# A change to a kernel

A Trainium2 kernel in Tile for eight cores. Each change is traced through the code before it is run; then its result is given, and at the end why.

## The inputs

From the reference program:

~~~python
D_MODEL = 1024
BATCH = 1
SEQ = 256
DEPTH = 2
MIX_WIDTH = D_MODEL
ATT_WIDTH = MIX_WIDTH // 2
FOURIER_WIDTH = MIX_WIDTH - ATT_WIDTH
N_HEADS = 8
HEAD_DIM = ATT_WIDTH // (2 * N_HEADS)
V_HEAD_DIM = 2 * HEAD_DIM
N_FGROUPS = 4
FGROUP_DIM = FOURIER_WIDTH // N_FGROUPS
IN_COLS = 3 * ATT_WIDTH + FOURIER_WIDTH
D_FF = ((8 * D_MODEL + 3 * 256 - 1) // (3 * 256)) * 256
Q_BLOCK = 128
LN_EPS = 1e-5
SUBLN_EPS = 1e-5
ALPHA = (2.0 * DEPTH) ** 0.25
BETA = (8.0 * DEPTH) ** -0.25
LAMBDA_STD = 0.1
DEPTH_2 = 1
N_ATTN_HEADS = 8
HEAD_DIM_2 = 64
ATTN_WIDTH = N_ATTN_HEADS * HEAD_DIM_2
N_CONV_GROUPS = 8
CONV_GROUP_DIM = 64
CONV_WIDTH = N_CONV_GROUPS * CONV_GROUP_DIM
CONV_KSIZE = 3
D_FF_2 = 2816
N_SUBLAYERS = 3
N_MOD = 3
EPS = 1e-6
FFN_RES_WEIGHT = 0.5
MIX_IN_WIDTH = 3 * CONV_WIDTH + 3 * ATTN_WIDTH + 2 * D_MODEL
_drawn_inputs = setup_float32
def setup_float32(seed=0):
    out = dict(first_inputs(seed))
    for name, value in second_inputs(seed + 1).items():
        if name != "x":
            out[name + "_2"] = value
    return out
def setup_float32(seed=0):
    import zlib
    import numpy as np
    out = dict(_drawn_inputs(seed))
    spreads = {}
    factors = {'ln_in_g': 4.515,
     'ln_in_b': 3.253,
     'lam_params': 4.548,
     'subln_g': 8.0,
     'b_f': 8.0,
     'ln1_g': 3.511,
     'ln1_b': 3.409,
     'ln2_g': 3.604,
     'ln2_b': 3.498,
     'norm1_g_2': 8.0,
     'norm2_g_2': 7.262,
     'b_merge_2': 8.0,
     'norm3_g_2': 64.0,
     'final_g_2': 7.961,
     'w_attn_out_2': 3.144}
    for name, (base, spread) in spreads.items():
        noise = np.random.default_rng([zlib.crc32(name.encode()), seed]).standard_normal(out[name].shape)
        drawn = base * np.exp(spread * noise) if base else spread * noise
        out[name] = __import__('jax').numpy.asarray(drawn.astype(out[name].dtype))
    for name, factor in factors.items():
        out[name] = (out[name] * factor).astype(out[name].dtype)
    return out
def setup_inputs():
    return {k: jnp.asarray(v).astype(jnp.bfloat16) for k, v in setup_float32(0).items()}
~~~

## The kernel

This version passes the check below. Parts that the changes do not touch are left out, as marked.

~~~python
import math
import numpy as np
import ml_dtypes
import concourse.bass as bass
from concourse import mybir
BF = mybir.dt.bfloat16
HF = mybir.dt.float16
F32 = mybir.dt.float32
I32 = mybir.dt.int32
ALU = mybir.AluOpType
ACT = mybir.ActivationFunctionType
AX = ("core_a", "core_b", "hbm")
ALPHA = 4.0 ** 0.25
NG = 2
N = 16
TG = 128
MF = [(0, 128), (128, 128), (224, 128)]
MAGIC = float(0x5F3759DF)
def input_shard_spec():
    return {
        "x": (None, AX, None),
        "w_f": (None, ("core_a", "core_b"), None, "hbm"),
# ... lines 23 to 33 left out
def _bf(a):
    return np.ascontiguousarray(np.asarray(a, np.float32).astype(ml_dtypes.bfloat16))
def _hf(a):
    return np.ascontiguousarray(np.asarray(a, np.float32).astype(np.float16))
def kernel(tc, ins, outs):
    nc = tc.nc
    out = outs[0]
    V, S, T, SY, GP = nc.vector, nc.scalar, nc.tensor, nc.sync, nc.gpsimd
    GROUPS = [list(range(8))]
# ... lines 43 to 65 left out
    with tc.sbuf_pool(name="w", bufs=1) as wp, tc.sbuf_pool(name="a", bufs=2) as ap, tc.sbuf_pool(name="a1", bufs=1) as a1, \
            tc.psum_pool(name="ps", bufs=1) as pp:
        def wt(shape, name, dt=BF):
            return wp.tile(shape, dt, name=name)
        def ps_mm(shape, dt=F32):
            return pp.tile(shape, dt, tag="mm", bufs=4, name="psmm")
        def ps_y(shape, dt=F32):
            return pp.tile(shape, dt, tag="y", bufs=2, name="psy")
        def ps_s(shape, dt=F32):
            return pp.tile(shape, dt, tag="s", bufs=2, name="pss")
        S.preload_act_table_set("natural_log_exp_and_others")
        xo = [ap.tile([N, 1024], BF, name=f"xo{j}", tag="part", bufs=2) for j in range(NG)]
# ... lines 78 to 87 left out
        ident, i32, i16, i64, iahi, ialo = (cm[:, k] for k in range(6))
# ... lines 89 to 93 left out
        wz = wt([128, 512], "wz")
# ... lines 95 to 109 left out
        win, wo, wg, wu, wd = {}, {}, {}, {}, {}
        loads = []
        def dyn(ap3, off, n):
            return ap3[:, :, bass.ds(pid * n + off, n)]
        def colsrc(t):
            return t.rearrange("(c p) f -> p c f", p=128)
        def q_load(dst, src, us):
            loads.append((dst, src, us))
# ... lines 118 to 128 left out
        def load_win(l):
            src = colsrc(ins["w_in"][l])
            q_load(win[l][0][:, :, 0:64], lambda: dyn(src, 0, 64), 0.73)
            q_load(win[l][0][:, :, 64:128], lambda: dyn(src, 1024, 64), 0.73)
            q_load(win[l][1][:], lambda: dyn(src, 512, 64), 0.73)
            for c in (0, 4):
                q_load(win[l][2][:, c:c + 4], lambda c=c: src[:, c:c + 4, bass.ds((pid // 2) * 128 + 1536, 128)], 0.73)
        def load_wo(l):
            src = ins["w_o"][l]
            q_load(wo[l][0:64, :].bitcast(BF), lambda: src[bass.ds(pid * 64, 64), :], 0.4)
            q_load(wo[l][64:128, :].bitcast(BF), lambda: src[bass.ds(pid * 64 + 512, 64), :], 0.4)
# ... lines 140 to 170 left out
        def q_prm(src, r0, n, c0=0, w=128):
            GP.dma_start(out=prow[r0:r0 + n, c0:c0 + w], in_=src)
# ... lines 173 to 209 left out
        for dst, off, n in ((wmB[:, :, 0:64], 1536, 64), (wmC[:, :, 0:64], 2048, 64),
                            (wmB[:, :, 64:128], 2560, 64), (wmC[:, :, 64:128], 0, 64),
                            (wmA[:, :, 0:64], 512, 64), (wmA[:, :, 64:128], 1024, 64),
                            (wmGa[:], 3072, 128), (wmGb[:], 4096, 128)):
            q_load(dst, lambda off=off, n=n: dyn(msrc, off, n), 0.73 if n == 64 else 1.46)
        q_load(wca[0:64], lambda: ins["w_conv_out_2"][0].rearrange("(r p) d -> p r d", p=64), 0.73)
        q_load(wca[64:128], lambda: ins["w_attn_out_2"][0].rearrange("(r p) d -> p r d", p=64), 0.73)
# ... lines 217 to 219 left out
        SYNC = mybir.DependencyInfo(mybir.DependencyClass.Sync, mybir.DependencyReason.DATA)
        def pump1(after=None):
            dst, src, us = loads[state["i"]]
            state["i"] += 1
            d = SY.dma_start(out=dst, in_=src())
            if after is not None:
                tc.add_manual_dep(d.ins, after.ins.name, SYNC, reason="pace loads")
            return us
        def pump(us, after=None):
            while us > 0 and state["i"] < len(loads):
                us -= pump1(after)
        def pump_to(n, after=None):
            while state["i"] < n:
                pump1(after)
        P = wt([128, 128], "P", F32)
        def pv(c0):
            return P[:, c0:c0 + 8]
        def bc(a):
            return a.unsqueeze(2).to_broadcast([128, 8, N])
        def bcn(a):
            return a.unsqueeze(1).to_broadcast([128, 8, N])
# ... lines 241 to 249 left out
        E = mybir.EngineType
        with tc.collective(replica_groups=GROUPS, shared_outs=shared, sems=45) as cc, \
                tc.manual_schedule(engines={E.PE, E.Activation, E.DVE, E.Pool, E.SP}):
            semi = iter(cc.sems)
            def gather(dst, src, pat):
                s = next(semi)
                inc = cc.remote_dma_broadcast_einops(dst, src, remote_sem=s, repeat=pat)
                cc.wait_inc(s, inc, acquire=[dst])
            def ag_x(i, j, xb):
                gather(Xb[i][:, :, j, :], xb.rearrange("p c n -> p (c n)"), "R p f -> S p R f")
            def ag_r(i, j, r):
                gather(Rr[i % 4][:, j], r, "R p n -> S p R n")
            def rows(i, j):
                return Rr[i % 4][:, j].rearrange("p s n -> p (s n)")
            def rs(i, j, part):
                s = next(semi)
                inc = cc.remote_dma_broadcast_einops(Rb[i][j][:], part, remote_sem=s,
                                                     rearrange="R p S f -> S p R f")
                cc.wait_inc(s, inc, acquire=[Rb[i][j][:]])
            def warm(n):
                ps = ps_mm([128, 512])
                for _ in range(n):
                    T.matmul(ps[:], lhsT=wz[:, 0:128], rhs=wz[:], start=True, stop=True)
            def sumres(res):
                ps = ps_s([128, 8, N])
                o = ps[:].rearrange("p c n -> p (c n)")
                hi, lo = (r.rearrange("p c n -> p (c n)") for r in res)
                T.matmul(o, lhsT=iahi, rhs=hi, start=True, stop=False, skip_group_check=True)
                T.matmul(o, lhsT=ialo, rhs=hi, start=False, stop=False, skip_group_check=True)
                T.matmul(o, lhsT=iahi, rhs=lo, start=False, stop=False, skip_group_check=True)
                return ps
            def sumr(i, j, st, ps=None):
                fresh = ps is None
                if fresh:
                    ps = ps_s([128, 8, N])
                o = ps[:].rearrange("p c n -> p (c n)")
                for r in range(8):
                    T.matmul(o, lhsT=st, rhs=Rb[i][j][:, r, :], start=(r == 0 and fresh), stop=(r == 7),
                             skip_group_check=True)
                return ps[:]
            def new_h():
                return ap.tile([128, 8, N], F32, name="h", bufs=6)
            def new_xb():
                return ap.tile([128, 8, N], HF, name="xb", bufs=6)
            def new_t():
                return ap.tile([128, 8, N], F32, name="hc", bufs=4)
            def tt(o, a, b, op):
                return V.tensor_tensor(o, a, b, op)
            def mean8(*srcs, tag=ps_mm):
                st = tag([128, len(srcs), N])
                for k, src in enumerate(srcs):
                    for c in range(8):
                        T.matmul(st[:, k, :], lhsT=ones, rhs=src[:, c], start=(c == 0), stop=(c == 7))
                return [st[:, k, :] for k in range(len(srcs))]
            def square(y):
                yb = ap.tile([128, 8, N], BF, name="yb1")
                S.activation(yb[:], y, ACT.Square)
                return yb
            def rinv(st, eps, k=0):
                n, w = st.shape
                r = ap.tile([n, w], F32, name="ln_r", bufs=4)
                S.activation(r[:], st, ACT.Ln, bias=eps[0:n, :])
                bias = {"bias": lnr[k][0:n, :]} if k else {}
                return r, S.activation(r[:], r[:], ACT.Exp, scale=-0.5, **bias)
            H = [None, None]
            def gpt(o, a, b, op):
                return GP.tensor_tensor(o, a, b, op)
            def split_h(j, t):
                hi, lo = new_xb(), new_xb()
                GP.tensor_copy(hi[:], t[:])
                gpt(lo[:], t[:], hi[:], ALU.subtract)
                H[j] = (hi[:], lo[:])
            def ln_first(ys, g, b, pumpB):
                ymr = []
                for j in range(NG):
                    y = ys[j]
                    yb2 = ap.tile([128, 2, 8, N], BF, name="yb2")
                    S.copy(yb2[:, 0], y)
# ... lines 328 to 331 left out
                    m2 = ap.tile([128, N], F32, name="ln_m2")
                    S.activation(m2[:], stm, ACT.Square)
                    m = ap.tile([128, N], F32, name="ln_m")
                    S.copy(m[:], stm)
                    var = ap.tile([128, N], F32, name="ln_var")
                    V.scalar_tensor_tensor(var[:], stq, 1e-5, m2[:], ALU.add, ALU.subtract)
                    r = ap.tile([128, N], F32, name="ln_r", bufs=4)
# ... lines 339 to 346 left out
                    if j == 1:
                        pump(pumpB, last)
                    ymr.append((t, xb))
                warm(6)
                for prm in prms[2:]:
                    q_prm(*prm)
                for j in range(NG):
                    t, xb = ymr[j]
                    mh, = mean8(xb[:])
                    tt(t[:], t[:], bcn(mh), ALU.subtract)
                    gpt(t[:], t[:], bc(b), ALU.add)
                    split_h(j, t)
            def ln_hop(i, st, g, bcen, pumpB, seq, fill0=None, fill1=None, cen=None, mid=(None, None)):
                res = [sumres(h) for h in H]
                if cen is not None:
                    csum(("d", cen, 0), wd[cen][0], V)
                    for k in (1, 2):
                        csum(("d", cen, k), wd[cen][k])
                if fill0:
                    fill0()
                hs = [None, None]
                def head(j):
                    y = sumr(i, j, st, res[j])
                    xb = new_xb()
                    tt(xb[:], y, bc(g), ALU.mult)
                    ag_x(i + 1, j, xb[:])
                    if mid[j]:
                        mid[j]()
                    hs[j] = [xb, new_t(), y, square(y)]
                def keep(j):
                    tt(hs[j][1][:], hs[j][2], bc(g), ALU.mult)
                def tail(j):
                    xb, t, y, yb = hs[j]
                    st, mg = mean8(yb[:], xb[:])
                    r, last = rinv(st, eps5, 5)
                    ag_r(i + 1, j, r[:])
                    if j == 1:
                        pump(pumpB, last)
                    tt(t[:], t[:], bcn(mg), ALU.subtract)
                    def post():
                        gpt(t[:], t[:], bcn(r[:]), ALU.mult)
                        gpt(t[:], t[:], bc(bcen), ALU.add)
                        split_h(j, t)
                    posts.append(post)
                posts = []
                def finish():
                    tail(1)
                    return posts
                head(0)
                head(1)
                keep(0)
                keep(1)
                if cen is not None:
                    for k in range(3):
                        csub(("d", cen, k), wd[cen][k], V)
                if fill1:
                    fill1()
                tail(0)
                if seq:
                    return finish
                return finish()
            pump_to(n_start)
            xt = [pp.tile([128, 8, N], BF, tag="s", bufs=2, name="pss") for _ in range(NG)]
            for j in range(NG):
                for c in range(8):
                    T.transpose(xt[j][:, c, :], xo[j][:, c * 128:(c + 1) * 128], cb16[0:16, 0, 0:16])
            P0 = wt([128, 16], "P0", F32)
            pt = ps_mm([128, 128], BF)
            T.transpose(pt[:, 0:16], prow0[:], cb16[0:16, 0, 0:16])
            V.tensor_copy(P0[:], pt[:, 0:16])
            ln_first([x[:] for x in xt], P0[:, 0:8], P0[:, 8:16], 11.5)
            ABt = wt([128, 2, 128], "AB", HF)
            AB = [ABt[:, l] for l in range(2)]
            neglam, subg = [wt([128, 1], f"nl{l}", F32) for l in range(2)], [wt([64, 1], f"sg{l}", F32) for l in range(2)]
            def prep_ab():
                p = ps_mm([128, 2, 2, 64])
                for l in range(2):
                    T.matmul(p[:, l, 0], lhsT=C128, rhs=wf[:, l], start=True, stop=True)
                    T.matmul(p[:, l, 1], lhsT=S128, rhs=wf[:, l], start=True, stop=True)
                return lambda: S.copy(ABt[:], p[:].rearrange("p l a b -> p l (a b)"))
            le = wt([128, 4], "le", F32)
            def prep_lam():
                lp = wt([128, 2, 2, 32], "lp", F32)
                for l in range(2):
                    V.tensor_tensor(lp[:, l], lamr[:, l, 0::2], lamr[:, l, 1::2], ALU.mult)
                ls = wt([128, 4], "ls", F32)
                V.reduce_sum(ls[:], lp[:].rearrange("p l a d -> p (l a) d"), axis=mybir.AxisListType.X)
                S.activation(le[:], ls[:], ACT.Exp)
            def prep_lam2():
                for l in range(2):
                    li = 0.8 - 0.6 * math.exp(-0.3 * l)
                    V.scalar_tensor_tensor(neglam[l][:], le[:, 2 * l + 1:2 * l + 2], -li, le[:, 2 * l:2 * l + 1], ALU.add, ALU.subtract)
            PM = wt([128, 4], "PM", F32)
            def prep_pm():
                pt = ps_mm([128, 4], BF)
                T.transpose(pt[:], prowM[:], cb16[0:4, 0, 0:4])
                V.tensor_copy(PM[:], pt[:])
                for l in range(2):
                    li = 0.8 - 0.6 * math.exp(-0.3 * l)
                    V.tensor_scalar(subg[l][:], PM[0:64, 2 + l:3 + l], 1.0 - li, None, ALU.mult)
            P16 = wt([128, 128], "P16", HF)
            P5 = wt([128, 48], "P5", F32)
            bcen = wt([128, 48], "bcen", F32)
            def prep_p():
                pt = ps_mm([128, 128], BF)
                T.transpose(pt[:], prow[:], identb)
                def copies():
                    V.tensor_copy(P[:], pt[:])
                    V.tensor_copy(P16[:], P[:])
                    V.tensor_scalar(P5[:], P[:, 16:64], 2.0 ** -5, None, ALU.mult)
                return copies
            def prep_p2():
                pm = ps_y([128, 48])
                T.matmul(pm[:], lhsT=ones, rhs=P16[:, 32:80], start=True, stop=True)
                bm = wt([128, 6], "bm", F32)
                return lambda: prep_p3(pm, bm)
            def prep_p3(pm, bm):
                V.reduce_sum(bm[:], pm[:].rearrange("p (a c) -> p a c", c=8), axis=mybir.AxisListType.X)
                V.tensor_tensor(bcen[:].rearrange("p (a c) -> p a c", c=8), P[:, 32:80].rearrange("p (a c) -> p a c", c=8),
                                bm[:].unsqueeze(2).to_broadcast([128, 6, 8]), ALU.subtract)
            def center_sum(w, acc):
                b = w.bitcast(BF)
                S.activation(b, b, ACT.Identity, accum_out=acc)
            cacc = {}
            def csum(key, w, eng=None):
                n = w.shape[0]
                cacc[key] = wt([n, 1], f"cacc{len(cacc)}", F32)
                if eng is V:
                    V.reduce_sum(cacc[key][:], w.bitcast(BF), axis=mybir.AxisListType.X)
                else:
                    center_sum(w, cacc[key][:])
            def csub(key, w, eng):
                acc, b = cacc[key][:], w.bitcast(BF)
                if eng is S:
                    S.mul(acc, acc, -1.0 / 1024)
                    S.activation(w, b, ACT.Identity, bias=acc)
                elif eng is GP:
                    GP.tensor_scalar(acc, acc, 1.0 / 1024, None, ALU.mult)
                    GP.tensor_tensor(w, b, acc.to_broadcast([w.shape[0], 1024]), ALU.subtract)
                else:
                    V.tensor_scalar(acc, acc, 1.0 / 1024, None, ALU.mult)
                    V.tensor_scalar(w, b, acc, None, ALU.subtract)
            NB = 64
            def bias_mm(pb, cols, v):
                for k, (get, n) in cols:
                    for c in range(8):
                        T.matmul(pb[0:n, k, :], lhsT=get(c), rhs=v[:, c:c + 1].to_broadcast([128, NB]), start=(c == 0), stop=(c == 7))
            Bf = {}
            def ffn_bias_steps(l, v, half):
                w = (wg, wu)[half][l]
                pb = ps_mm([128, 3, NB])
                for m, (m0, mf) in enumerate(MF):
                    bias_mm(pb, [(m, (lambda c: w[c // 2][:, c % 2, m0:m0 + mf], mf))], v)
                    yield
                B = ap.tile([128, 3], F32, name=f"Bf{half}")
                V.tensor_copy(B[:], pb[:, :, 0])
                Bf[l, half] = B
                yield
            def ffn_bias(l, v, half):
                for _ in ffn_bias_steps(l, v, half):
                    pass
            def nat(a, j):
                return a.rearrange("p (s j n) -> p s j n", s=8, j=2)[:, :, j, :]
            def proj1(ps, w, X, ncol, j):
                for c in range(8):
                    m = T.matmul(nat(ps, j), lhsT=w[:, c, 0:ncol], rhs=X[:, :, j, c * N:(c + 1) * N],
                                 start=(c == 0), stop=(c == 7))
                return m
            BANKS = ((0, 3), (3, 6), (6, 8))
            def part_mm(srcs, ws, allocs):
                ys = [al([128, c1 - c0, TG]) for al, (c0, c1) in zip(allocs, BANKS)]
                last = len(srcs) - 1
                for y, (c0, c1) in zip(ys, BANKS):
                    for m in range(len(srcs)):
                        for c in range(c0, c1):
                            T.matmul(y[:, c - c0, :], lhsT=ws[m][:, c * 128:(c + 1) * 128], rhs=srcs[m],
                                     start=(m == 0 and c == c0), stop=(m == last), skip_group_check=True)
                return ys
            def part_send(i, j, ys):
                part = ap.tile([128, 8, 8, N], HF, name="part", tag="part", bufs=2)
                for y, (c0, c1), cp in zip(ys, BANKS, (S.copy, V.tensor_copy, S.copy)):
                    last = cp(part[:, :, c0:c1, :], y[:].rearrange("p c (s n) -> p s c n", s=8))
                rs(i, j, part[:].rearrange("p s c n -> p s (c n)"))
                if j == 1:
                    pump(GAP.get(i, 0.0), last)
                return last
            GAP = {0: 0.1, 2: 0.1, 5: 0.1}
            YA, YB = (ps_y, ps_y, ps_s), (ps_mm, ps_mm, ps_mm)
            def ffn(i, l, fin=None, posts=()):
                X = Xb[i]
                lns = lnsc[1 if l == "b" else 0]
                bg = Bf[l, 0]
                def mms(ps, w, j):
                    for m, (m0, mf) in enumerate(MF):
                        for c in range(8):
                            T.matmul(ps[0:mf, m, :].rearrange("p (s n) -> p s n", s=8), lhsT=w[c // 2][:, c % 2, m0:m0 + mf],
                                     rhs=X[:, :, j, c * N:(c + 1) * N], start=(c == 0), stop=(c == 7))
                def scale_r(t, ps, j):
                    V.tensor_tensor(t[:], ps[:], rows(i, j).unsqueeze(1).to_broadcast([128, 3, TG]), ALU.mult)
                def silu1(g, j):
                    t = ap.tile([128, 3, TG], F32, name="tg")
                    gc = ap.tile([128, 3, TG], F32, name="gc")
                    scale_r(t, g, j)
                    for m in range(3):
                        V.tensor_scalar(gc[:, m], t[:, m], bg[:, m:m + 1], -40.0, ALU.add, ALU.max)
                    S.activation(gc[:], gc[:], ACT.Exp, scale=-1.0)
                    S.activation(gc[:], gc[:], ACT.Ln, bias=one1[:])
                    S.activation(gc[:], gc[:], ACT.Exp, scale=-1.0, bias=lns[:])
                    return gc, t
                def silu2(gct):
                    gc, t = gct
                    gpt(t[:], t[:], bg[:].unsqueeze(2).to_broadcast([128, 3, TG]), ALU.add)
                    for ms in (slice(0, 2), slice(2, 3)):
                        gpt(gc[:, ms], t[:, ms], gc[:, ms], ALU.mult)
                def glu(gct, u, j):
                    bu = Bf[l, 1]
                    gc, t = gct[0], ap.tile([128, 3, TG], F32, name="tu_")
                    act = ap.tile([128, 3, TG], HF, name="act")
                    scale_r(t, u, j)
                    for m in range(3):
                        V.scalar_tensor_tensor(act[:, m], t[:, m], bu[:, m:m + 1], gc[:, m], ALU.add, ALU.mult)
                    return [act[:, m, :] for m in range(3)]
                wdl = wd[l]
                gA = ps_mm([128, 3, TG])
                if l == 0:
                    ada_in()
                    csum(("o", 1), wo[1][:])
                    csub(("o", 1), wo[1][:], V)
                for p in posts:
                    p()
                mms(gA, wg[l], 0)
                if fin:
                    for p in fin():
                        p()
                cA = silu1(gA, 0)
                silu2(cA)
                gB = ps_mm([128, 3, TG])
                mms(gB, wg[l], 1)
                cB = silu1(gB, 1)
                uA = ps_mm([128, 3, TG])
                mms(uA, wu[l], 0)
                aA = glu(cA, uA, 0)
                uB = ps_mm([128, 3, TG])
                mms(uB, wu[l], 1)
                silu2(cB)
                aB = glu(cB, uB, 1)
                ysA = part_mm(aA, wdl, YA)
                part_send(i, 0, ysA)
                ysB = part_mm(aB, wdl, YB)
                part_send(i, 1, ysB)
            bt = wt([128, 80], "bt", F32)
            ca = wt([128, 8], "ca", HF)
            mo = wt([128, 9], "mo", F32)
            mod = wt([128, 9, 8], "mod", F32)
            Gm, gatem = [wt([128, 8], f"G{k}", F32) for k in range(3)], [mod[:, 3 * k + 2] for k in range(3)]
            shm = [mod[:, 3 * k] for k in range(3)]
            sh16 = wt([128, 3, 8], "sh16", HF)
            gG = [wt([128, 8], f"gG{k}", F32) for k in range(3)]
            Gs = [wt([128, 8], f"Gs{k}", F32) for k in range(3)]
            ct = wt([128, 8], "ct", F32)
            def ada_in():
                pt = ps_mm([128, 128], BF)
                T.transpose(pt[:, 0:72], brow[0:72, :], cb16[0:72, 0, 0:72])
                T.transpose(pt[:, 72:80], crow[0:8, :], cb16[0:8, 0, 0:8])
                S.copy(bt[:], pt[:, 0:80])
                V.tensor_scalar(ct[:], pt[:, 72:80], -40.0, None, ALU.max)
                S.activation(ct[:], ct[:], ACT.Exp, scale=-1.0)
                S.activation(ct[:], ct[:], ACT.Ln, bias=one1[:])
                S.activation(ct[:], ct[:], ACT.Exp, scale=-1.0)
                gpt(ca[:], ct[:], bt[:, 72:80], ALU.mult)
            def ada_mm(ms):
                pm = ps_mm([128, len(ms), NB])
                for k, m in enumerate(ms):
                    for c in range(8):
                        T.matmul(pm[:, k, :], lhsT=wada[c // 2][:, c % 2, m * 128:(m + 1) * 128],
                                 rhs=ca[:, c:c + 1].to_broadcast([128, NB]), start=(c == 0), stop=(c == 7))
                return lambda: V.tensor_copy(mo[:, ms[0]:ms[-1] + 1], pm[:, :, 0])
            def ada_out():
                V.tensor_tensor(mod[:].rearrange("p a c -> p (a c)"), Ab[:].rearrange("p r m -> p (r m)"), bt[:, 0:72], ALU.add)
                V.tensor_copy(sh16[:], mod[:, 0::3])
                V.scalar_tensor_tensor(Gm[0][:], mod[:, 1], 1.0, pv(80), ALU.add, ALU.mult)
            def ada_out2():
                for k in (1, 2):
                    V.scalar_tensor_tensor(Gm[k][:], mod[:, 3 * k + 1], 1.0, pv(80 + 8 * k), ALU.add, ALU.mult)
                for k in range(3):
                    V.tensor_scalar(Gs[k][:], Gm[k + 1][:] if k < 2 else pv(104), 2.0 ** -8, None, ALU.mult)
                for k in range(3):
                    V.tensor_tensor(gG[k][:], gatem[k], Gs[k][:], ALU.mult)
            Bm1 = wt([128, 3], "Bm1", F32)
            def mix_bias(k0, k1):
                pb = ps_mm([128, 3, NB])
                wqv, wk, wuu = win[1]
                bias_mm(pb, [(k, (lambda c, w=w: w[:, c, :], n)) for k, (w, n) in enumerate(((wk, 64), (wqv, 128), (wuu, 128)))][k0:k1],
                        P16[:, 64:72])
                if k0 == 0:
                    bmix.append(lambda: [V.tensor_copy(Bm1[0:64, 0:1], pb[0:64, 0:1, 0]), V.tensor_copy(Bm1[:, 1:2], pb[:, 1:2, 0])])
                else:
                    bmix.append(lambda: V.tensor_copy(Bm1[:, 2:3], pb[:, 2:3, 0]))
            bmix = []
            def mix1(hop, l, Bm=None, fin=None):
                X = Xb[hop]
                wqv, wk, wuu = win[l]
                pss = [[ps_y([128, 256]) for _ in range(2)], [ps_s([128, 256]) for _ in range(2)]]
                pqv, pk, pu = ps_mm([128, 256]), ps_mm([64, 256]), ps_mm([128, 256])
                qT = a1.tile([64, 256], HF, name="qT")
                kT = a1.tile([64, 256], HF, name="kT")
                vT = a1.tile([128, 256], HF, name="vT")
                uT = a1.tile([128, 256], HF, name="uT")
                tk, tq, tu = (a1.tile([n, 256], F32, name=f"t{k}") for k, n in (("k", 64), ("q", 128), ("u", 128)))
                qscale = -(32.0 ** -0.5)
                def scaled(t, ps, j):
                    V.tensor_tensor(nat(t[:], j), nat(ps[:], j), Rr[hop % 4][0:t.shape[0], j], ALU.mult)
                for f in bmix if l else ():
                    f()
                for j in range(NG):
                    proj1(pk[:], wk, X, 64, j)
                    if j == 0 and fin:
                        posts = fin()
                    proj1(pqv[:], wqv, X, 128, j)
                    if l == 1:
                        proj1(pu[:], wuu, X, 128, j)
                        scaled(tk, pk, j)
                        S.activation(nat(kT[:], j), nat(tk[:], j), ACT.Identity, bias=Bm[0:64, 0:1])
                        scaled(tq, pqv, j)
                        V.tensor_scalar(nat(qT[:], j), nat(tq[0:64], j), Bm[0:64, 1:2], qscale, ALU.add, ALU.mult)
                        scaled(tu, pu, j)
                        gpt(nat(uT[:], j), nat(tu[:], j), Bm[:, 2:3].unsqueeze(2).to_broadcast([128, 8, N]), ALU.add)
                for qb in range(2):
                    for cp in range(2):
                        T.matmul(pss[qb][cp][:], lhsT=ident, rhs=sd[:, qb, :], start=True, stop=False,
                                 skip_group_check=True)
                if l == 0:
                    proj1(pu[:], wuu, X, 128, 0)
                    S.mul(qT[:], pqv[0:64, :], qscale)
                    V.tensor_copy(kT[:], pk[:])
                    csum(("o", 0), wo[0][:])
                    prep_lam()
                else:
                    gpt(vT[64:128, :], tq[64:128], Bm[64:128, 1:2].to_broadcast([64, 256]), ALU.add)
                    for p in posts:
                        p()
                for qb in range(2):
                    for cp in range(2):
                        T.matmul(pss[qb][cp][:], lhsT=qT[32 * cp:32 * cp + 32, qb * 128:(qb + 1) * 128],
                                 rhs=kT[32 * cp:32 * cp + 32, :], start=False, stop=True, skip_group_check=True)
                if l == 0:
                    proj1(pu[:], wuu, X, 128, 1)
                mx = a1.tile([128, 4], F32, name="mx")
                sm = a1.tile([128, 4], F32, name="sm")
                e = a1.tile([128, 2, 2, 256], HF, name="e", tag="u1")
                D = a1.tile([128, 4, 128], HF, name="D", tag="u2")
                rr = a1.tile([128, 4], F32, name="rr")
# ... lines 699 to 704 left out
                if l == 0:
                    csub(("o", 0), wo[0][:], GP)
                    prep_lam2()
                else:
                    adac = ada_mm(range(0, 3))
                aT = a1.tile([128, 2, 2, 128], HF, name="aT", tag="u3")
                v = a1.tile([128, 2, 64], HF, name="v")
                uab = a1.tile([128, 2, 128], HF, name="uab")
                def pvt_mm():
                    pvt = ps_mm([128, 2, 64], HF)
                    for tb in range(2):
                        T.transpose(pvt[:, tb, :], vT[64:128, tb * 128:(tb + 1) * 128], cm[64:128, 0, 64:128])
                    return pvt
                def pf_mm():
                    pf = ps_y([128, 2, 128])
                    for tb in range(2):
                        T.matmul(pf[:, tb, :], lhsT=uT[:, tb * 128:(tb + 1) * 128], rhs=AB[l], start=True, stop=True)
                    return pf
                def pf2_mm():
                    pf2 = ps_y([128, 256])
                    k = 0
                    for ab in range(2):
                        for tb in range(2):
                            T.matmul(pf2[64:128, :], lhsT=uab[:, tb, ab * 64:(ab + 1) * 64], rhs=cs[:, 2 * ab + tb, :],
                                     start=(k == 0), stop=(k == 3))
                            k += 1
                    return pf2
                def pa_mm(pa, qb):
                    for kb in range(2):
                        for cp in range(2):
                            T.matmul(pa[:, kb, :], lhsT=e[:, qb, cp, kb * 128:(kb + 1) * 128],
                                     rhs=D[:, 2 * qb + cp, :], start=(cp == 0), stop=(cp == 1))
                def dscale(eng, k):
                    if k % 2:
                        V.tensor_scalar(D[:, k, :], ident, rr[:, k:k + 1], neglam[l][:], ALU.mult, ALU.mult)
                    elif eng is V:
                        V.tensor_scalar(D[:, k, :], ident, rr[:, k:k + 1], None, ALU.mult)
                    else:
                        S.mul(D[:, k, :], ident, rr[:, k:k + 1])
                V.reciprocal(rr[:, 0:2], sm[:, 0:2])
                dscale(V, 0)
                dscale(V, 1)
                pa0 = ps_mm([128, 2, 128])
                if l == 1:
                    pvt = pvt_mm()
                    pf = pf_mm()
                    pa_mm(pa0, 0)
                    pa1 = ps_mm([128, 2, 128])
                    adac2 = ada_mm(range(3, 6))
                    V.tensor_copy(v[:], pvt[:])
                    V.tensor_copy(uab[:], pf[:])
                else:
                    pa_mm(pa0, 0)
                    V.tensor_copy(vT[64:128, :], pqv[64:128, :])
                    V.tensor_copy(uT[:], pu[:])
                    pvt = pvt_mm()
                    pa1 = ps_mm([128, 2, 128])
                    abc = prep_ab()
                V.reciprocal(rr[:, 2:4], sm[:, 2:4])
                dscale(S, 2)
                dscale(V, 3)
                pa_mm(pa1, 1)
                if l == 0:
                    abc()
                V.tensor_copy(aT[:, 0], pa0[:])
                S.copy(aT[:, 1], pa1[:])
                if l == 0:
                    V.tensor_copy(v[:], pvt[:])
                    pf = pf_mm()
                    V.tensor_copy(uab[:], pf[:])
                else:
                    pf2 = pf2_mm()
                    adac()
                    adac2()
                af = a1.tile([128, 256], HF, name="af")
                osq = a1.tile([64, 256], BF, name="osq")
                orr = a1.tile([64, 256], F32, name="orr")
                po = ps_mm([64, 256])
                for qb in range(2):
                    for kb in range(2):
                        T.matmul(po[:, qb * 128:(qb + 1) * 128], lhsT=v[:, kb, :], rhs=aT[:, qb, kb, :],
                                 start=(kb == 0), stop=(kb == 1))
                S.activation(osq[:], po[:], ACT.Square)
                pst = ps_s([64, 256])
                T.matmul(pst[:], lhsT=cb16[0:64, 1, 0:64], rhs=osq[:], start=True, stop=True)
                if l == 0:
                    pf2 = pf2_mm()
                    prep_pm()
                    pcopy = prep_p()
                else:
                    S.activation(af[64:128, :], pf2[64:128, :], ACT.Identity, bias=PM[64:128, l:l + 1])
                    adac3 = ada_mm(range(6, 9))
                S.activation(orr[:], pst[:], ACT.Ln, scale=16.0, bias=eps5[0:64, :])
                S.activation(orr[:], orr[:], ACT.Exp, scale=-0.5)
                V.scalar_tensor_tensor(af[0:64, :], po[:], subg[l][:], orr[:], ALU.mult, ALU.mult)
                if l == 0:
                    pcopy()
                    S.activation(af[64:128, :], pf2[64:128, :], ACT.Identity, bias=PM[64:128, l:l + 1])
                else:
                    adac3()
                    gather(Ab[:], mo[:], "R p f -> S p R f")
                ysA = part_mm([nat(af[:], 0)], [wo[l][:]], YA)
                part_send(hop, 0, ysA)
                ysB = part_mm([nat(af[:], 1)], [wo[l][:]], YB)
                part_send(hop, 1, ysB)
            def ln_bias(l, half):
                ffn_bias(l, P16[:, 32 + 8 * l:40 + 8 * l], half)
            p3 = []
            mix1(0, 0)
            posts = ln_hop(0, ident, P5[:, 0:8], bcen[:, 0:8], 6.8, False, lambda: [p3.append(prep_p2()), ln_bias(0, 0)], lambda: [p3[0](), ln_bias(0, 1)], cen=0)
            ffn(1, 0, posts=posts)
            fin = ln_hop(1, i32, P5[:, 32:40], bcen[:, 32:40], 9.0, True, None, mid=(lambda: mix_bias(0, 2), lambda: mix_bias(2, 3)))
            mix1(2, 1, Bm1, fin)
            posts = ln_hop(2, ident, P5[:, 8:16], bcen[:, 8:16], 7.5, False, lambda: ln_bias(1, 0), lambda: ln_bias(1, 1), cen=1)
            ada_out()
            ffn(3, 1, posts=posts)
            HG = [None, None]
            def ln_rms_hop(i):
                res = [sumres(h) for h in H]
                ada_out2()
                gGl, bGl = wt([128, 8], "gGl", F32), wt([128, 8], "bGl", F32)
                tt(gGl[:], pv(56), Gm[0][:], ALU.mult)
# ... lines 827 to 831 left out
                def first(j):
                    y = sumr(i, j, i32, res[j])
                    next(bsu)
                    yb = square(y)
                    t, t2 = new_t(), new_t()
                    tt(t[:], y, bc(gGl[:]), ALU.mult)
                    tt(t2[:], y, bc(pv(56)), ALU.mult)
                    c[j] = dict(t=t, t2=t2, r=rinv(mean8(yb[:], tag=ps_y)[0], eps5)[0])
                def tr(j, k):
                    tt(c[j][k][:], c[j][k][:], bcn(c[j]["r"][:]), ALU.mult)
                def send(j):
                    xb = new_xb()
                    tt(xb[:], c[j]["t"][:], bc(bGl[:]), ALU.add)
                    ag_x(i + 1, j, xb[:])
                def hval(j):
                    h = new_h()
                    tt(h[:], c[j]["t2"][:], bc(pv(72)), ALU.add)
                    H[j] = h[:]
                    c[j]["q"] = square(h[:])
                def second(j):
                    r2, last = rinv(mean8(c[j]["q"][:], tag=ps_y)[0], eps6)
                    ag_r(i + 1, j, r2[:])
                    if j == 1:
                        pump(6.5, last)
                    def post():
                        HG[j] = new_h()
                        gpt(HG[j][:], H[j], bc(Gs[0][:]), ALU.mult)
                    posts.append(post)
                posts = []
                first(0)
                tr(0, "t")
# ... lines 863 to 875 left out
                def finish():
                    second(1)
                    return posts
                return finish
            fin = ln_rms_hop(3)
            def rms_hop(i, st, k, pumpB, seq, fill0=None, fill1=None):
                if fill0:
                    fill0()
                hs = [None, None]
                def head(j):
                    ps = sumr(i, j, st)
                    t, xb, h = new_t(), new_xb(), new_h()
                    tt(t[:], ps, bc(gG[k - 1][:]), ALU.mult)
                    tt(xb[:], t[:], HG[j][:], ALU.add)
                    ag_x(i + 1, j, xb[:])
                    t = new_t()
                    tt(t[:], ps, bc(gatem[k - 1]), ALU.mult)
                    tt(h[:], t[:], H[j], ALU.add)
                    H[j] = h[:]
                    hs[j] = square(h[:])
                def tail(j):
                    r, last = rinv(mean8(hs[j][:])[0], eps6, 8)
                    ag_r(i + 1, j, r[:])
                    if j == 1:
                        pump(pumpB, last)
                    h = H[j]
                    def post():
                        HG[j] = new_h()
                        gpt(HG[j][:], h, bc(Gs[k][:]), ALU.mult)
                    posts.append(post)
                posts = []
                def finish():
                    tail(1)
                    return posts
                head(0)
                head(1)
                if fill1:
                    fill1()
                tail(0)
                if seq:
# ... lines 916 to 919 left out
            def mixer_bias(ks):
                pb = ps_mm([128, 5, NB])
                ws = (wmC, wmB, wmA, wmGa, wmGb)
                bias_mm(pb, [(k, (lambda c, w=ws[k]: w[:, c, :], 128)) for k in ks], sh16[:, 1])
                if ks[0] == 0:
                    V.tensor_copy(Bm2[:, 0:3], pb[:, 0:3, 0])
                else:
                    V.tensor_tensor(Bm2[:, 3:5], pb[:, 3:5, 0], P[:, 112:114], ALU.add)
            fin = rms_hop(4, i16, 1, 6.5, True, lambda: [mixer_bias((0, 1, 2)), mixer_bias((3, 4))])
            X = Xb[5]
            pz = [ps_y([128, 128]), ps_y([128, 256])]
            T.matmul(pz[0][:], lhsT=ident, rhs=maskneg, start=True, stop=False, skip_group_check=True)
            T.matmul(pz[1][:, 128:256], lhsT=ident, rhs=maskneg, start=True, stop=False, skip_group_check=True)
            pqv, pkc, pcc = ps_mm([128, 256]), ps_mm([128, 256]), ps_mm([128, 256])
            tk, tq, tc_ = (a1.tile([128, 256], F32, name=f"t{k}") for k in ("k2", "q", "u"))
            qT = a1.tile([64, 256], HF, name="qT")
            kT = a1.tile([64, 256], HF, name="kT")
            for j in range(NG):
                proj1(pkc[:], wmC, X, 128, j)
                proj1(pqv[:], wmB, X, 128, j)
                if j == 0:
                    posts = fin()
                proj1(pcc[:], wmA, X, 128, j)
                for t, ps in ((tk, pkc), (tq, pqv), (tc_, pcc)):
                    V.tensor_tensor(nat(t[:], j), nat(ps[:], j), Rr[5 % 4][:, j], ALU.mult)
                    if t is tk:
                        S.activation(nat(kT[:], j), nat(tk[0:64], j), ACT.Identity, bias=Bm2[0:64, 0:1])
                    elif t is tq:
                        V.tensor_scalar(nat(qT[:], j), nat(tq[0:64], j), Bm2[0:64, 1:2], 0.125, ALU.add, ALU.mult)
            vT = a1.tile([128, 256], HF, name="vT")
            T.matmul(pz[1][:], lhsT=qT[:, 128:256], rhs=kT[:, :], start=False, stop=True, skip_group_check=True)
            T.matmul(pz[0][:], lhsT=qT[:, 0:128], rhs=kT[:, 0:128], start=False, stop=True, skip_group_check=True)
            V.tensor_scalar(vT[64:128, :], tq[64:128], Bm2[64:128, 1:2], None, ALU.add)
            cx = a1.tile([64, 256], F32, name="cx", tag="u2")
            S.activation(cx[:], tc_[64:128], ACT.Identity, bias=Bm2[64:128, 2:3])
            z0 = a1.tile([128, 128], F32, name="z0", tag="u0")
            z1 = a1.tile([128, 256], F32, name="z1")
            P0_ = a1.tile([128, 129], F32, name="Pp0")
            P1_ = a1.tile([128, 257], F32, name="Pp1", tag="u1")
            zz = a1.tile([128, 256], F32, name="zz", tag="u3")
# ... lines 960 to 969 left out
            vp = ap.tile([64, 258], F32, name="vp", bufs=1)
            GP.memset(vp[:, 0:2], 0.0)
            for p in posts:
                p()
            V.scalar_tensor_tensor(vp[:, 2:258], tc_[0:64], Bm2[0:64, 2:3], cx[:], ALU.add, ALU.mult)
            cb = ap.tile([64, 256], F32, name="cb", bufs=1)
# ... lines 976 to 980 left out
            yc = ap.tile([64, 256], F32, name="yc", bufs=1)
            af = a1.tile([128, 256], HF, name="af")
            aa = ap.tile([128, 384], HF, name="aa", bufs=1)
# ... lines 984 to 988 left out
            for w in (wmGa, wmGb):
                pg = ps_s([128, 256])
                for j in range(NG):
                    proj1(pg[:], w, X, 128, j)
                pgs.append(pg)
            pvt = ps_mm([128, 2, 64], HF)
            for tb in range(2):
                T.transpose(pvt[:, tb, :], vT[64:128, tb * 128:(tb + 1) * 128], cm[64:128, 0, 64:128])
            v = a1.tile([128, 2, 64], HF, name="v")
            S.copy(v[:], pvt[:])
            warm(4)
            pat1, pat0 = ps_mm([128, 256], HF), ps_mm([128, 128], HF)
            aT2 = ap.tile([128, 384], HF, name="aT2", bufs=1)
            for b in (1, 2):
# ... lines 1003 to 1013 left out
            sg = [ap.tile([128, 256], F32, name=f"sgm{k}", bufs=1) for k in range(2)]
            def gate_clamp(k):
                for j in range(NG):
                    V.tensor_tensor(nat(sg[k][:], j), nat(pgs[k][:], j), Rr[5 % 4][:, j], ALU.mult)
                V.tensor_scalar(sg[k][:], sg[k][:], Bm2[:, 3 + k:4 + k], -40.0, ALU.add, ALU.max)
# ... lines 1019 to 1028 left out
            def branch(k, p0, j):
                py = ps_mm([128, 8, N])
                for r in range(8):
                    T.matmul(py[:], lhsT=wca[p0:p0 + 64, r, :], rhs=nat(Mb[p0:p0 + 64, r, :], j), start=(r == 0), stop=(r == 7))
                mt = ap.tile([128, 8, N], F32, name=f"m{k}")
                V.tensor_tensor(mt[:], nat(sg[k][:], j), py[:], ALU.mult)
                return mt
            mbs = [branch(1, 64, j) for j in range(NG)]
            mgs = []
            for j in range(NG):
                ma = branch(0, 0, j)
                mg = ap.tile([128, 8, N], HF, name="mg")
# ... lines 1041 to 1047 left out
            def final(j):
                ps = sumr(6, j, i64)
                t, h, xf = new_t(), new_h(), ap.tile([128, N, 4, 2], HF, name="xf")
# ... lines 1051 to 1061 left out
                vc, junk = ap.tile([64, 1], F32, name="vcol"), ap.tile([64, N], F32, name="junk")
# ... lines 1063 to 1067 left out
                r = ap.tile([64, 1], F32, name="rcol")
                GP.tensor_tensor(r[:], vc[:], mhalf[0:64, :], ALU.pow)
                yield
                ot = ap.tile([64, 256], BF, name="ot")
# ... lines 1072 to 1080 left out
~~~

## The check

Each version is built for the chip and then run in the instruction-level simulator with its race detector on. The run must end, and the outputs must be finite and agree with the reference within bounds. A version can fail by a data race, a semaphore race, a deadlock, NaN or inf, wrong values, a read of memory that it has not written, or a refusal by the build. The simulator fills memory that was never written with NaN and refuses most reads of bytes that still belong to an earlier tile. Tile gives a tile its slot at its first write; tiles of one tag take their slots in the order in which the code first writes them, while other ready work may be reordered; a deadlock over slots is found when the kernel is built. The race detector takes semaphore waits and drains, with what follows from them, as order. Queue order serves between TensorE's matmuls and transposes, except in the row-tile case below; on another engine it does not order a compute instruction's write after an earlier compute instruction's read, whatever the distance. It also counts as data races, when nothing orders them, two engines on one PSUM bank and 32-partition quadrant, reads included; two matmuls from different row tiles of one tiling mode into one bank and quadrant; and two Pool instructions in which different Q7 cores both read or both write the same 16 partitions, the cores being counted from each operand's start partition. A wait on an engine's compute instruction covers its earlier compute instructions. Most reads of SBUF or PSUM bytes last written under another tensor's name are refused, padding included.

## Change 1, to the kernel above

~~~diff
--- before.py
+++ after.py
@@ -396,11 +396,11 @@
                 head(1)
                 keep(0)
                 keep(1)
+                if fill1:
+                    fill1()
                 if cen is not None:
                     for k in range(3):
                         csub(("d", cen, k), wd[cen][k], V)
-                if fill1:
-                    fill1()
                 tail(0)
                 if seq:
                     return finish
@@ -438,7 +438,7 @@
                     V.scalar_tensor_tensor(neglam[l][:], le[:, 2 * l + 1:2 * l + 2], -li, le[:, 2 * l:2 * l + 1], ALU.add, ALU.subtract)
             PM = wt([128, 4], "PM", F32)
             def prep_pm():
-                pt = ps_mm([128, 4], BF)
+                pt = ps_s([128, 4], BF)
                 T.transpose(pt[:], prowM[:], cb16[0:4, 0, 0:4])
                 V.tensor_copy(PM[:], pt[:])
                 for l in range(2):
@@ -513,9 +513,13 @@
                                  start=(c == 0), stop=(c == 7))
                 return m
             BANKS = ((0, 3), (3, 6), (6, 8))
-            def part_mm(srcs, ws, allocs):
+            def spin(o, n):
+                for _ in range(n):
+                    T.matmul(o, lhsT=wz[:, 0:o.shape[0]], rhs=wz[:, 0:o.shape[1]], start=True, stop=True, skip_group_check=True)
+            def part_mm(srcs, ws, allocs, n=0):
                 ys = [al([128, c1 - c0, TG]) for al, (c0, c1) in zip(allocs, BANKS)]
                 last = len(srcs) - 1
+                spin(ys[0][:].rearrange("p c t -> p (c t)"), n)
                 for y, (c0, c1) in zip(ys, BANKS):
                     for m in range(len(srcs)):
                         for c in range(c0, c1):
@@ -569,11 +573,12 @@
                 wdl = wd[l]
                 gA = ps_mm([128, 3, TG])
                 if l == 0:
-                    ada_in()
                     csum(("o", 1), wo[1][:])
-                    csub(("o", 1), wo[1][:], V)
+                    ada_act()
                 for p in posts:
                     p()
+                if l == 0:
+                    gpt(ca[:], ct[:], bt[:, 72:80], ALU.mult)
                 mms(gA, wg[l], 0)
                 if fin:
                     for p in fin():
@@ -583,6 +588,8 @@
                 gB = ps_mm([128, 3, TG])
                 mms(gB, wg[l], 1)
                 cB = silu1(gB, 1)
+                if l == 0:
+                    csub(("o", 1), wo[1][:], V)
                 uA = ps_mm([128, 3, TG])
                 mms(uA, wu[l], 0)
                 aA = glu(cA, uA, 0)
@@ -610,10 +617,10 @@
                 T.transpose(pt[:, 72:80], crow[0:8, :], cb16[0:8, 0, 0:8])
                 S.copy(bt[:], pt[:, 0:80])
                 V.tensor_scalar(ct[:], pt[:, 72:80], -40.0, None, ALU.max)
+            def ada_act():
                 S.activation(ct[:], ct[:], ACT.Exp, scale=-1.0)
                 S.activation(ct[:], ct[:], ACT.Ln, bias=one1[:])
                 S.activation(ct[:], ct[:], ACT.Exp, scale=-1.0)
-                gpt(ca[:], ct[:], bt[:, 72:80], ALU.mult)
             def ada_mm(ms):
                 pm = ps_mm([128, len(ms), NB])
                 for k, m in enumerate(ms):
@@ -671,12 +678,13 @@
                         V.tensor_scalar(nat(qT[:], j), nat(tq[0:64], j), Bm[0:64, 1:2], qscale, ALU.add, ALU.mult)
                         scaled(tu, pu, j)
                         gpt(nat(uT[:], j), nat(tu[:], j), Bm[:, 2:3].unsqueeze(2).to_broadcast([128, 8, N]), ALU.add)
+                if l == 0:
+                    proj1(pu[:], wuu, X, 128, 0)
                 for qb in range(2):
                     for cp in range(2):
                         T.matmul(pss[qb][cp][:], lhsT=ident, rhs=sd[:, qb, :], start=True, stop=False,
                                  skip_group_check=True)
                 if l == 0:
-                    proj1(pu[:], wuu, X, 128, 0)
                     S.mul(qT[:], pqv[0:64, :], qscale)
                     V.tensor_copy(kT[:], pk[:])
                     csum(("o", 0), wo[0][:])
@@ -745,6 +753,8 @@
                 dscale(V, 0)
                 dscale(V, 1)
                 pa0 = ps_mm([128, 2, 128])
+                if l == 0:
+                    spin(pa0[:].rearrange("p a b -> p (a b)"), 6)
                 if l == 1:
                     pvt = pvt_mm()
                     pf = pf_mm()
@@ -753,6 +763,7 @@
                     adac2 = ada_mm(range(3, 6))
                     V.tensor_copy(v[:], pvt[:])
                     V.tensor_copy(uab[:], pf[:])
+                    prep_pm()
                 else:
                     pa_mm(pa0, 0)
                     V.tensor_copy(vT[64:128, :], pqv[64:128, :])
@@ -763,6 +774,8 @@
                 V.reciprocal(rr[:, 2:4], sm[:, 2:4])
                 dscale(S, 2)
                 dscale(V, 3)
+                if l == 0:
+                    spin(pa1[:].rearrange("p a b -> p (a b)"), 2)
                 pa_mm(pa1, 1)
                 if l == 0:
                     abc()
@@ -789,7 +802,6 @@
                 T.matmul(pst[:], lhsT=cb16[0:64, 1, 0:64], rhs=osq[:], start=True, stop=True)
                 if l == 0:
                     pf2 = pf2_mm()
-                    prep_pm()
                     pcopy = prep_p()
                 else:
                     S.activation(af[64:128, :], pf2[64:128, :], ACT.Identity, bias=PM[64:128, l:l + 1])
@@ -803,7 +815,7 @@
                 else:
                     adac3()
                     gather(Ab[:], mo[:], "R p f -> S p R f")
-                ysA = part_mm([nat(af[:], 0)], [wo[l][:]], YA)
+                ysA = part_mm([nat(af[:], 0)], [wo[l][:]], YA, 4 if l == 0 else 0)
                 part_send(hop, 0, ysA)
                 ysB = part_mm([nat(af[:], 1)], [wo[l][:]], YB)
                 part_send(hop, 1, ysB)
@@ -811,7 +823,7 @@
                 ffn_bias(l, P16[:, 32 + 8 * l:40 + 8 * l], half)
             p3 = []
             mix1(0, 0)
-            posts = ln_hop(0, ident, P5[:, 0:8], bcen[:, 0:8], 6.8, False, lambda: [p3.append(prep_p2()), ln_bias(0, 0)], lambda: [p3[0](), ln_bias(0, 1)], cen=0)
+            posts = ln_hop(0, ident, P5[:, 0:8], bcen[:, 0:8], 6.8, False, lambda: [p3.append(prep_p2()), ln_bias(0, 0)], lambda: [ln_bias(0, 1), p3[0](), ada_in()], cen=0)
             ffn(1, 0, posts=posts)
             fin = ln_hop(1, i32, P5[:, 32:40], bcen[:, 32:40], 9.0, True, None, mid=(lambda: mix_bias(0, 2), lambda: mix_bias(2, 3)))
             mix1(2, 1, Bm1, fin)
~~~

### Trace

1. The hunks in order.
 - ln_hop: `fill1()` now runs before the `csub(("d", cen, k), wd[cen][k], V)` loop.
 - prep_pm: `pt` [128,4] BF moves from tag "mm" (4 slots) to tag "s" (2 slots).
 - New `spin(o, n)`; `part_mm` gains `n=0` and spins on `ys[0]`.
 - ffn: `ada_in()` leaves; `ada_act()` comes in after `csum`; the `ca` product follows the posts; `csub(("o", 1), ...)` follows `silu1(gB, 1)`.
 - ada_in is split: `ada_act` takes the three activations on `ct`.
 - mix1: the l == 0 `proj1(pu[:], wuu, X, 128, 0)` moves ahead of the mask matmuls into `pss`.
 - mix1: `spin(pa0, 6)` at l == 0.
 - mix1: `prep_pm()` is added after `V.tensor_copy(uab[:], pf[:])`.
 - mix1: `spin(pa1, 2)` at l == 0.
 - mix1: `prep_pm()` is removed after `pf2 = pf2_mm()`.
 - mix1: `part_mm(..., YA, 4 if l == 0 else 0)`.
 - The hop 0 call: fill1 becomes `[ln_bias(0, 1), p3[0](), ada_in()]`.

2. Does the earlier `fill1` read something that csub must write first? In hop 0 it runs `ln_bias(0, 1)`, which reads `wu[0]` and `P16`; `prep_p3`, which reads `pm`, `P` and writes `bcen`; and `ada_in`, which reads `brow`, `crow`, `cb16`. In hop 2 it runs `ln_bias(1, 1)` on `wu[1]`. None touches `wd[cen]`, which csub rewrites. `wd` is first read as fp16 weights in the later ffn's `part_mm`, after csub in program order, so Tile draws that dependency. Also, `bcen` is first read in `tail(0)`'s `post`, which the posts list runs in ffn. The order holds.

3. Does fill1 starve a tag? `ln_bias(0, 1)` takes one "mm" tile, freed by `V.tensor_copy(B[:], pb[:, :, 0])`. `p3[0]()` releases the "y" tile `pm`. `ada_in` takes one "mm" tile `pt`, freed by `S.copy(bt[:], pt[:, 0:80])` and the V clamp. Each reader is issued beside its writer, so four "mm" slots suffice and no reader waits on a later allocation.

4. Is the split of `ada_in` complete? `bt` and `ct` are written in fill1 of hop 0, then `ada_act()` runs Exp, Ln, Exp on `ct` in ffn(1, 0), then `gpt(ca[:], ct[:], bt[:, 72:80], ALU.mult)` writes `ca`. The first reader of `ca` is `ada_mm` in mix1(2, 1), later. The Pool operands are SBUF tiles. `bt`, `ct` and `ca` are created before `mix1(0, 0)` is called, so the closures find them. Order and names hold.

5. Does the late `csub(("o", 1), ...)` miss its reader? `csum(("o", 1), ...)` fills `cacc` earlier in the same ffn, csub rewrites `wo[1]` on VectorE after `cB`, and the first matmul on `wo[1]` is `part_mm` of mix1(2, 1). The key exists and the write precedes the read.

6. spin operands. For `pa0`, o is [128,256] F32, so lhsT is `wz[:, 0:128]` and rhs is `wz[:, 0:256]`; for `ys[0]` o is [128,384], 1536 bytes, within one 2 KiB bank. `wz` is [128,512], already read by `warm`. Could the junk survive into the sum? In `pa_mm` the pair cp = 0, 1 for kb = 0 opens with `start=(cp == 0)`, which overwrites columns 0 to 127; kb = 1 opens again and overwrites columns 128 to 255. In `part_mm` for y[0], m = 0: c = 0 has start true and clears the bank's bits; c = 1 and c = 2 have start false and find clear bits, so they overwrite. The Trainium skill's PSUM page states both: the first_mm matmul clears the bits over the whole bank, and a matmul without it overwrites where a bit is clear. The spin results are discarded, all on one engine and one row tile.

7. The moved `proj1(pu[:], wuu, X, 128, 0)`: it writes 8 accumulating matmuls into strided columns of `pu` with start at c == 0. The mask matmuls go to `pss` banks of tags "y" and "s". The j = 1 group of `pu` opens later with its own start, clearing bits of a finished j = 0 group while leaving its data. Tags differ, so first-write order within "mm" (pk, pqv, pu) is the same. Nothing breaks.

8. The moved `prep_pm()`. The added line stands at the indent of `V.tensor_copy(v[:], pvt[:])` and directly before `else:`. The enclosing test is `if l == 1:`. So it runs only in the l == 1 pass, mix1(2, 1). The removed call stood under `if l == 0:` beside `pcopy = prep_p()`. Who then writes `PM` and `subg` in the first pass, mix1(0, 0)?

9. Hand run of mix1(0, 0), l = 0. The branch taken is the `else`: `pa_mm(pa0, 0)`, the copies of vT and uT, `pvt_mm`, `pa1`, `prep_ab`. Then `abc()`, aT, `v`, `pf`, `uab`, `po`, `osq`, `pst`, `pf2 = pf2_mm()`, `pcopy = prep_p()`. `orr` follows. Next comes `V.scalar_tensor_tensor(af[0:64, :], po[:], subg[l][:], orr[:], ...)`, which reads `subg[0]`, [64,1] F32. After `pcopy()` comes `S.activation(af[64:128, :], pf2[64:128, :], ACT.Identity, bias=PM[64:128, l:l + 1])`, which reads `PM[64:128, 0:1]`.

10. Is there another writer? `subg` is written only by `V.tensor_scalar(subg[l][:], PM[0:64, 2 + l:3 + l], ...)` within prep_pm, and `PM` only by `V.tensor_copy(PM[:], pt[:])` there. The printed lines hold no other call: `prep_p` writes P, P16 and P5; `prep_lam2` writes neglam. The left-out lines 699 to 704 of mix1 are not altered by the diff, and the version before needed just the removed call. Both names are bufs=1 tiles of pool "w", each with its own tag, so no earlier tile left bytes under those names.

11. So in the first pass, `subg[0]` and `PM` are read before any write, on every schedule: no reordering moves a call made in mix1(2, 1) in front of a read in mix1(0, 0), because the reads are issued first and the later write would have to follow them. The simulator's fill of NaN would also reach `af`, but the read itself comes first.

12. The tag change in prep_pm at l == 1: `ps_s` has two slots, held by `pss[1]`, whose scores the softmax (in left-out lines) is expected to read earlier; `pst` takes "s" afterwards. This is a secondary matter and is not needed for the verdict.

13. Forecast. The reorderings in ln_hop, ffn and ada, and the spins, close by the lines quoted. The certain fault is the l == 0 pass reading `subg[0]` and `PM[64:128, 0:1]`, whose only writer moved under `if l == 1:`. It precedes any consequence such as NaN in `af`, so a read of never-written memory is expected to be the first failure.

Verdict before the run: it reads memory that it has not written, or goes out of bounds (chance of passing: 3 in 100).

### Result

The version read memory that it had not written, or went out of bounds.

~~~text
concourse.bass_interp.WorkerFailure: Worker process crashed during simulation: 1 (exit code 1), 2 (exit code 1), 3 (exit code 1), 4 (exit code 1), 5 (exit code 1), 6 (exit code 1), 7 (exit code 1), 8 (exit code 1)
Worker 1 raised RuntimeError: Attempt to read data for sbuf tensor PM_415 (id: 126) accessed memory that's uninitialized
(The other workers' errors are in this exception's `raised`, and on stderr.)
~~~

## Trying a fix

Steps 8 to 11 of the trace found this fault. The message's `PM_415` is the tile `PM` read at l == 0; the added `prep_pm()` under `if l == 1:` is the line at fault. A repair must fill `PM` and `subg` in the first pass, beside that pass's `uab` copy.

~~~diff
--- before.py
+++ after.py
@@ -764,5 +764,4 @@
                     V.tensor_copy(v[:], pvt[:])
                     V.tensor_copy(uab[:], pf[:])
-                    prep_pm()
                 else:
                     pa_mm(pa0, 0)
@@ -786,4 +785,5 @@
                     pf = pf_mm()
                     V.tensor_copy(uab[:], pf[:])
+                    prep_pm()
                 else:
                     pf2 = pf2_mm()
~~~

`prep_pm()` now writes `PM` and both `subg` tiles before either reader in mix1(0, 0), and they last into the second pass. Its `pt` takes an "s" slot after the scores in `pss[1]` have likely been read by the left-out softmax, and its only reader is issued next, so `pst` finds two slots workable. The remaining risk is a second fault in the spins or the moved `ada_in()`, which the early crash may have hidden. Chance of passing: 87 in 100.

The patched version passed the check.

The pass confirms that filling `PM` and `subg` in the first pass cures the fault; the patched version was not run on a chip. The place beside the `uab` copy is one choice and not a must, since before the change the call stood later at l == 0, after `pf2 = pf2_mm()`, and that version passed. The two hunks were tested together, so neither is proven alone. The patch gives up only the call in `mix1(2, 1)`, whose work the l == 0 call already does, and keeps `ps_s`. That the scores in `pss[1]` are read by then was a guess at left-out lines, marked likely.

## Why change 1 failed

The rule, no read of unwritten memory, comes from the message. It names `PM` alone; that `subg[0]` was unwritten too follows from the code, as `prep_pm` is its only printed writer. Before the change, the `prep_pm()` beside `pcopy = prep_p()` protected these lines: it ran at l == 0, ahead of both reads, and filled both `subg` entries, so l = 1 was served too.

A chip would be harmed (not run): by the code, layer 0's `af` would be scaled and biased by whatever bytes SBUF held.

The trace in hindsight. The forecast was right; steps 8 to 11 decided it and hold.

Step 3 is false in "Each reader is issued beside its writer" for one of its three tiles: `pm` is written by `prep_p2` in fill0 and read by `p3[0]()` in fill1. It holds one "y" slot between them, and no printed line there takes another, so the step's conclusion stands.

Step 12 rested on left-out lines for the softmax reads of `pss[1]` and left the "s" tag open. The patched version keeps `ps_s` but calls `prep_pm` at l == 0, so the tag is shown to pass there; at l == 1, where step 12 asked, change 1 itself was built and reached the simulator, so there was no deadlock over the "s" slots there.

To carry over. When a helper call that fills tiles is moved between branches on `l`, check that the branch of the first pass still runs it before the first read of each tile it writes.
